# A change to a kernel

A Trainium2 kernel in raw Bass. Each change is traced through the code before it is run; then its result is given, and at the end why.

## The inputs

From the reference program:

~~~python
D_MODEL = 1024
BATCH = 1
SEQ = 256
DEPTH = 1
ATT_Q_HEADS = 8
ATT_KV_HEADS = 2
ATT_HEAD_DIM = 64
WINDOW = 128
ATT_BLOCK = 128
GLA_HEADS = 4
GLA_DK = 64
GLA_DV = 128
GLA_GATE_RANK = 16
GLA_GATE_NORMALIZER = 16.0
GLA_CHUNK = 64
N_EXPERTS = 32
TOP_K = 4
D_EXPERT = 1024
SWIGLU_LIMIT = 7.0
SWIGLU_ALPHA = 1.702
MOE_BLOCK = 128
NORM_EPS = 1e-6
ATT_WIDTH = ATT_Q_HEADS * ATT_HEAD_DIM
ATT_KV_WIDTH = ATT_KV_HEADS * ATT_HEAD_DIM
GLA_K_WIDTH = GLA_HEADS * GLA_DK
GLA_V_WIDTH = GLA_HEADS * GLA_DV
MIX_WIDTH = ATT_WIDTH + GLA_V_WIDTH
IN_SPLITS = (ATT_WIDTH, ATT_KV_WIDTH, ATT_KV_WIDTH, GLA_K_WIDTH, GLA_K_WIDTH, GLA_V_WIDTH, GLA_V_WIDTH, GLA_GATE_RANK)
IN_WIDTH = 2 * ATT_WIDTH + 2 * ATT_KV_WIDTH + 2 * GLA_K_WIDTH + 2 * GLA_V_WIDTH + GLA_GATE_RANK - ATT_WIDTH
HEAD_DIM = 64
NSA_HEADS = 4
NSA_W = NSA_HEADS * HEAD_DIM
NSA_CMP_LEN = 32
NSA_CMP_STRIDE = 16
NSA_CMP_HIDDEN = 256
NSA_SEL_BLOCK = 64
NSA_TOPN = 16
NSA_WINDOW = 512
MOBA_HEADS = 4
BIG = 1e9
def setup_inputs(seed=0):
    out = dict(first_inputs(seed))
    for name, value in second_inputs(seed + 1).items():
        if name != "x":
            out[name + "_2"] = value
    for name, value in third_inputs(seed + 2).items():
        if name != "x":
            out[name + "_3"] = value
    return out
def setup_inputs(seed=0):
    import zlib
    import numpy as np
    out = dict(_drawn_inputs(seed))
    spreads = {}
    factors = {'g_post_mix': 2.821,
     'g_post_ffn': 5.619,
     'sinks': 3.042,
     'b_mlp1': 4.62,
     'b_mlp2': 5.574,
     'c_3': 8.0,
     'w_ada_3': 8.0,
     'b_ada_3': 8.0,
     'norm1_3': 8.0,
     'norm2_3': 8.0,
     'w_in_3': 8.0,
     'w_ret_o_3': 8.0,
     'q_norm_3': 8.0,
     'kv_norm_3': 8.0,
     'w_uq_3': 8.0,
     'w_ukv_3': 8.0,
     'w_mla_o_3': 8.0,
     'w_out_3': 8.0,
     'w_grp_3': 8.0,
     'b_grp_3': 64.0,
     'w_exp_3': 8.0,
     'b_exp_3': 64.0,
     'w1_3': 8.0,
     'w3_3': 8.0,
     'w2_3': 8.0,
     'final_norm_3': 7.933}
    for name, (base, spread) in spreads.items():
        noise = np.random.default_rng([zlib.crc32(name.encode()), seed]).standard_normal(out[name].shape)
        drawn = base * np.exp(spread * noise) if base else spread * noise
        out[name] = __import__('jax').numpy.asarray(drawn.astype(out[name].dtype))
    for name, factor in factors.items():
        out[name] = (out[name] * factor).astype(out[name].dtype)
    return out
~~~

## The kernel

This version passes the check below. Parts that the changes do not touch are left out, as marked.

~~~python
from contextlib import ExitStack
import numpy as np
import concourse.bass as bass
from concourse import mybir
F32 = mybir.dt.float32
ALU = mybir.AluOpType
ACT = mybir.ActivationFunctionType
AX = mybir.AxisListType
P = 128
S = 256
NT = S // P
D = 1024
KT = D // P
E1, F1 = 32, 1024
# ... lines 15 to 17 left out
NCMP = 15
# ... lines 19 to 23 left out
BANK = 512
# ... lines 25 to 29 left out
PASSES = E1 + TOP1 * S // C1
C3 = 32
JOBS = 4
QUADS = E3 // JOBS
# ... lines 34 to 37 left out
THROUGH, ORDER, OF_PASS = 1, 1 + E1, 1 + 2 * E1
END1 = OF_PASS + PASSES + 2
OF_CHOICE = END1
COUNT3 = OF_CHOICE + PASSES + 2
THROUGH3 = COUNT3 + 1
QUAD_OF = THROUGH3 + QUADS
WORK_COLUMNS = QUAD_OF + PASSES3 + 2
NIOTA = 96
PART = 4
# ... lines 47 to 55 stand in the diff
    ("retT", [], 4), ("reto", [2, 2], 0), ("cqT", [], 3), ("uq", [4, 4], 0), ("ukv", [8], 0),
    ("mlaT", [], 4), ("mlao", [3, 1], 0), ("mergeT", [], 4), ("out3", [3, 1], 0),
# ... lines 58 to 60 left out
    first, end, first_slab, release, product, slab = {}, {}, {}, [], 0, 0
# ... lines 62 to 68 left out
        end[name] = product
    return first, end, first_slab, release
def constants():
    p, j = np.arange(P)[:, None], np.arange(2 * P)[None, :]
    rel = p + P - j
    window = np.where((rel >= 0) & (rel < P), 0.0, NEG)
    causal = np.where(rel >= 0, 0.0, NEG)
# ... lines 76 to 118 left out
def build(nc, I, out, rel_scratch):
    first, end, first_slab, release = product_plan()
    landed = landed_plan()
    with ExitStack() as ctx:
        def sb(name, shape):
            return ctx.enter_context(nc.sbuf_tensor(name, shape, F32))
        def sem(name):
            return ctx.enter_context(nc.semaphore(name))
        ring = sb("ring", [P, SLOTS, SLAB])
        X = sb("X", [P, NT, D])
# ... lines 129 to 131 left out
        Y = HTY[:, KT * S:].rearrange("p (a d) -> p a d", a=NT)
# ... lines 133 to 138 left out
        BIAS = sb("BIAS", [P, 8, S])
        BIASC = sb("BIASC", [P, NT, 4, NCMP])
# ... lines 141 to 149 left out
        work = ctx.enter_context(nc.sbuf_tensor("work", [P, WORK_COLUMNS], mybir.dt.int32))
# ... lines 151 to 187 left out
        att_stat = [{n: stat[:, 144 + 32 * b + 4 * i:148 + 32 * b + 4 * i]
                     for i, n in enumerate(("max", "shift", "sum", "inv", "sink"))} for b in range(2)]
        relv = Y[0:8, 1, 0:BANK]
        onehot = Y[0:33, 1, BANK:2 * BANK]
        slab_landed = [sem(f"slab_landed{i}") for i in range(SLOTS + EARLY)]
        product_ready, product_free = sem("product_ready"), sem("product_free")
        rel_consts_landed, consts_landed, first_landed = sem("rel_consts_landed"), sem("consts_landed"), sem("first_landed")
        vec_landed = [sem(f"vec_landed{i}") for i in range(GVSLOTS)]
        vec_used = sem("vec_used")
        zeros_ready, zeros_again = sem("zeros_ready"), sem("zeros_again")
        rel_stored, rel_landed = sem("rel_stored"), sem("rel_landed")
        moe1_params_landed = sem("moe1_params_landed")
        block2_params_landed, tables_landed = sem("block2_params"), sem("tables")
        x_landed, stored = sem("x_landed"), sem("stored")
        dve_step, act_step = sem("dve_step"), sem("act_step")
        var_ready, std_ready = sem("var_ready"), sem("std_ready")
        cond_ready, h1_ready, loglog_ready = (sem(n) for n in ("cond_ready", "h1_ready", "loglog_ready"))
        mix_ready, h2_ready, route_shift, route_exp, gates_ready = (sem(n) for n in (
            "mix_ready", "h2_ready", "route_shift", "route_exp", "gates_ready"))
        m1 = {n: sem("m1_" + n) for n in (
            "counted", "listed", "masked", "pick", "pick_back", "gather", "slots_read", "turn_tokens", "gather_read", "back", "back_read",
# ... lines 209 to 217 stand in the diff
            "turn_read", "down", "down_read", "back", "back_read", "sum", "step")}
        m3_landed = [sem(f"m3_landed{i}") for i in range(6)]
        m3_half_used = [sem(f"m3_half_used{h}") for h in range(2)]
        out_root = sem("out_root")
        x1_ready, blocks_ready, conv_gated, conv_ready, convln_ready, keep_ready, log_ready = (sem(n) for n in (
            "x1_ready", "blocks_ready", "conv_gated", "conv_ready", "convln_ready", "keep_ready", "log_ready"))
        y2_ready, relu_ready, x2_ready, u1_ready, cq_ready, rope_ready = (sem(n) for n in (
            "y2_ready", "relu_ready", "x2_ready", "u1_ready", "cq_ready", "rope_ready"))
        ret_scores, ret_decayed, ret_out, ret_copied, ret_ready, mlarope_ready = (sem(n) for n in (
            "ret_scores", "ret_decayed", "ret_out", "ret_copied", "ret_ready", "mlarope_ready"))
        ret_gated, merge_ready, u2_ready, final_ready, mla_ready, convsilu_ready = (sem(n) for n in (
            "ret_gated", "merge_ready", "u2_ready", "final_ready", "mla_ready", "convsilu_ready"))
        att = {n: sem("att_" + n) for n in (
            "scores", "scores_read", "shift", "probs", "turned", "turned_copied", "out", "out_read", "sink")}
        lin = {n: sem("lin_" + n) for n in ("spans", "span_exp", "spans_weighed", "parts", "part_exp", "parts_weighed", "merged")}
        sS, sP, sPT = carve(6400, 4, S), carve(7424, 4, S), carve(8448, 2, 4, P)
        BIASR, BIASCR, flip = carve(6400, 8, S), carve(8448, NT, 4, NCMP), carve(8704, P)
        ada_bias = [scr[0:6 * D // P, col:col + P] for col in (6144, 5120)]
# ... lines 236 to 240 left out
        GVV, GG = carve(2304, NT, BANK), carve(3328, NT, BANK)
        GA, GZ, GL, CUM = carve(4352, S), carve(4608, 2, S), carve(5120, 2, S), carve(5632, 2, S)
# ... lines 243 to 248 stand in the diff
        PICK, PICKG = borrow(3072, NT, C1), borrow(3136, NT, STRIPS1, C1)
        GT, EPLACE, MASK = borrow(3392, NT, E1), borrow(3456, NT, E1), borrow(3520, NT, E1)
# ... lines 251 to 254 left out
        OFFSET1, WORK = borrow(3980, PASSES + 2), borrow(5440, END1)
        KEY, LAST, KEPT, SWAP = borrow(4046, E1), borrow(4078, E1), borrow(4110, E1), borrow(5440 + END1, E1)
        CHOICE, MOVED = borrow(5440 + END1 + E1, PASSES + 2), borrow(5440 + END1 + E1 + PASSES + 2, PASSES + 2)
        least, star, gap = stat[:, 141:142], stat[:, 142:143], stat[:, 143:144]
        gatesT, b2row, GTWICE = borrow(4160, P), borrow(4416, BANK), borrow(4928, NT, 2, E1)
        m1_slabs = [shaped(ring[:, j, :], (2, 2 * F1)) for j in range(3)] + [
            MOD[:, 1:5, :].rearrange("p (k m) d -> p k (m d)", k=2), shaped(HTY[:, :], (4, D)), carve(9216, 4, D)]
        flat_h = H.rearrange("p a d -> p (a d)")
        KL, KN = shaped(flat_h[:, 0:D], (len(WIDE), 2, P)), shaped(flat_h[:, D:2 * D], (len(NARROW), 2, S))
        LD = shaped(HTY[:, 0:8 * S], (2, PART, S))
        AT = shaped(flat_h[:, D:2 * D], (4, S)), shaped(HTY[:, D:D + 4 * P], (4, P))
        NP = shaped(HTY[:, 0:D], (len(NARROW) * NT, 4, P // 2))
# ... lines 267 to 277 left out
        convw = carve(2944, 2, 32)
# ... lines 279 to 328 left out
        def bias_of(u, pair):
            kind, t, grp, nk, _ = units[u]
# ... lines 331 to 338 left out
        def values_of(u, kt, h):
            kind, _, grp, _, _ = units[u]
# ... lines 341 to 346 left out
            if kind == "win":
                return VW[:, kt, :]
            if kind == "moba":
# ... lines 350 to 363 left out
        block = ctx.enter_context(nc.Block())
        def kpn(ap):
# ... lines 366 to 372 stand in the diff
            at = [0]
            def slab():
                s = at[0]
                at[0] += 1
                if s >= SLOTS + EARLY:
                    sp.wait_ge(product_ready, release[s - SLOTS - (EARLY if s < 2 * SLOTS + EARLY else 0)])
                return s
            def load(s, dst, src):
                sp.dma_start(dst, src).then_inc(slab_landed[place(s)], 16)
# ... lines 382 to 385 left out
            with nc.allow_non_contiguous_dma("short vectors"):
                for dst, src in ((cvec[:, 0, :], I["c"][0].rearrange("(p k) -> p k", k=KT)),
                                 (cvec[:, 1, :], I["c_3"][0].rearrange("(p k) -> p k", k=KT)),
                                 (ada_bias[0], I["b_ada"][0].rearrange("(n c) -> n c", c=P)), (ident[:, :], I["c_ident"])):
                    sp.dma_start(dst, src).then_inc(first_landed, 16)
            sp.dma_start(X[:, :, :], I["x"][0].rearrange("(a p) n -> p a n", p=P)).then_inc(x_landed, 16)
            def ada_view(ap):
                return ap.rearrange("(p k) n -> p k n", k=KT)
            wide = list(range(0, 6 * D + 1, BANK))
# ... lines 395 to 399 left out
            def choice(position):
                return sp.value_load(work[0:1, bass.ds(position + ORDER, 1)], min_val=0, max_val=E1 - 1)
            def expert_slab(e, j, dst=None):
                if j < 4:
                    src = I["w_mlp1"][0][e][2 * P * j:2 * P * (j + 1), :].rearrange("(p k) n -> p k n", p=P)
                    sp.dma_start(m1_slabs[j] if dst is None else dst, src).then_inc(m1_landed[j], 16)
                else:
# ... lines 407 to 421 stand in the diff
                    sp.wait_ge(m1_slab_used[j], through)
                    expert_slab(own, j)
                if begin:
                    behind = choice(e + 1)
# ... lines 426 to 431 stand in the diff
                expert_slab(1, j, m1_arrivals[j])
# ... lines 433 to 448 stand in the diff
            for kv in range(2):
                s = slab()
# ... lines 451 to 466 left out
            for grp in range(2):
# ... lines 468 to 470 left out
                for half in range(2):
                    dst = shaped(places[place(s)][:, 2304:3072], (3, 4, 64))[:, :, :, 32 * half:32 * half + 32]
# ... lines 473 to 482 left out
            def expert_slab(q, j, dst=None, landed=None):
                dst = m3_slabs[j] if dst is None else dst
                landed = m3_landed[j] if landed is None else landed
                if j < 4:
                    k0, first_expert = 2 * BANK // 2 * (j // 2), JOBS * q + 2 * (j % 2)
                    for x, w in enumerate((w1, w3e)):
                        sp.dma_start(dst[:, :, x], w[bass.ds(first_expert, 2)][:, k0:k0 + BANK, :].rearrange("e (p k) n -> p e k n", p=P))\
                            .then_inc(landed, 16)
                else:
                    sp.dma_start(dst, w2.rearrange("(q e) (p c) n -> c q p e n", e=JOBS, c=2)[j - 4][bass.ds(q, 1)].rearrange("q p e n -> (q p) e n"))                        .then_inc(landed, 16)
            def arrivals(q):
                for j in range(2):
                    sp.wait_ge(moved[j], q + E1)
                    expert_slab(q, j, m3_arrivals[j])
            def next_quad(q, begin, arrivals_first=False):
                through = sp.value_load(work[0:1, bass.ds(q + (THROUGH3 - 1), 1)], min_val=1, max_val=PASSES3)
                sp.wait_ge(m3_half_used[1], through)
# ... lines 500 to 503 left out
                sp.wait_ge(m3["down"], through)
# ... lines 505 to 508 left out
            sp.wait_ge(merge_ready, NT)
# ... lines 510 to 512 left out
            sp.wait_ge(product_ready, end["out3"])
            for j in (3, 4, 5):
                expert_slab(0, j)
            sp.wait_ge(u2_ready, NT)
            expert_slab(1, 0, m3_arrivals[0])
            sp.wait_ge(product_ready, end["route3"])
            expert_slab(1, 1, m3_arrivals[1])
            sp.wait_ge(m3["counted"], 1)
            next_quad(1, True, arrivals_first=True)
            with sp.Fori(2, QUADS - 1) as q:
                next_quad(q, True)
            next_quad(QUADS - 1, False)
            for a in range(NT):
                sp.wait_ge(final_ready, a + 1)
                sp.dma_start(out[0][P * a:P * (a + 1), :], H[:, a, :]).then_inc(stored, 16)
            sp.wait_ge(stored, 16 * NT)
        @block.gpsimd
        def _(pool):
            n = [0]
            def const(dst, src, landed=consts_landed):
                n[0] += 1
                pool.dma_start(dst, src).then_inc(landed, 16)
            def row(ap):
                return ap.partition_broadcast(P)
            def vector(v):
                if v >= GVSLOTS:
                    pool.wait_ge(vec_used, v - GVSLOTS + 1)
                name = VECTORS[v]
                src = I[name] if name == "final_norm_3" else I[name][0]
# ... lines 542 to 548 stand in the diff
                                                   (KC[:, :, :], 0.0))):
                    pool.memset(area, value).then_inc(zeros_ready, 1)
                    pool.wait_ge(zeros_ready, i + 1)
                pool.wait_ge(slab_landed[place(first_slab["in1"])], landed[first_slab["in1"]])
                vector(1)
                vector(2)
                const(window[:, :], I["c_window"])
                const(causal[:, :], I["c_causal"])
                const(diag[:, :], I["c_diag"])
                const(same[:, :], I["c_same"])
                const(heads2[:, :], I["c_heads2"])
                const(tri[:, :], I["c_tri"])
                const(iota, I["c_iota"])
                const(wr1[:, :, :], kpn(I["w_router"][0]))
                const(wr3[:, :, 0:G3], kpn(I["w_grp_3"][0]))
                const(wr3[:, :, G3:], kpn(I["w_exp_3"][0]))
                const(wgu[:, :], I["w_gla_gate_up"][0])
                const(b_gate, I["b_gla_gate"][0].rearrange("(c p) -> p c", p=P))
                const(conv_bias, I["conv_dw_b_2"][0].rearrange("(c p) -> p c", p=P))
                const(cmp_pe, I["nsa_cmp_pe_2"][0].rearrange("a (j r) d -> (r d) a j", r=2))
                const(b_router, row(I["b_router"][0]))
                const(b_route3[:, 0:G3], row(I["b_grp_3"][0]))
                const(b_route3[:, G3:], row(I["b_exp_3"][0]))
                const(qn_row, row(I["q_norm_3"][0]))
                const(kvn_row, row(I["kv_norm_3"][0]))
                const(gla_norm, row(I["g_gla_norm"][0]))
                const(sinks, row(I["sinks"][0]))
                const(conv_g, row(I["conv_ln_g_2"][0]))
                const(conv_b, row(I["conv_ln_b_2"][0]))
                const(hgrn_g, row(I["hgrn_norm_g_2"][0]))
# ... lines 579 to 584 stand in the diff
            with nc.allow_non_contiguous_dma("every sixteenth distance"):
                for t in range(NT):
# ... lines 587 to 610 stand in the diff
            for kv in range(2):
                pool.dma_start(cmp_b1[kv], I["nsa_cmp_b1_2"][0][kv:kv + 1, :]).then_inc(block2_params_landed, 16)
# ... lines 613 to 618 left out
            pool.dma_start(decay, I["c_decay"].rearrange("p (h s) -> p h s", h=4)).then_inc(tables_landed, 16)
            pool.dma_start(ropes, I["c_ropes"].rearrange("p (h s) -> p h s", h=4)).then_inc(tables_landed, 16)
            for v in range(8, 11):
                vector(v)
            for j in range(2):
                pool.wait_ge(early_landed[j], 32 + 32)
                pool.sem_inc(moved[j], 1)
            pool.wait_ge(m3["counted"], 1)
            with pool.Fori(1, QUADS) as q:
                through = pool.value_load(work[0:1, bass.ds(q + (THROUGH3 - 1), 1)], min_val=1, max_val=PASSES3)
                for j in range(2):
                    pool.wait_ge(m3_landed[j], 32 * q)
                    pool.wait_ge(m3_half_used[0], through)
                    pool.sem_inc(moving, 1)
                    pool.tensor_copy(m3_slabs[j], m3_arrivals[j]).then_inc(moved[j], 1)
        @block.tensor
        def _(pe):
            done = [0]
            def bank():
                if done[0] >= PBANKS:
                    pe.wait_ge(product_free, done[0] - PBANKS + 1)
                return ps[:, done[0] % PBANKS, :]
            def close(mm):
                mm.then_inc(product_ready, 1)
                done[0] += 1
            def weights(s):
                pe.wait_ge(slab_landed[place(s)], landed[s])
# ... lines 646 to 722 left out
            def queries_of(u, pair):
                kind, t, grp, _, _ = units[u]
# ... lines 725 to 728 left out
            def keys_of(u, pair):
                kind, t, grp, nk, _ = units[u]
# ... lines 731 to 733 left out
            def scores(u):
                kind, t, grp, nk, _ = units[u]
# ... lines 736 to 747 left out
            def attend(u):
                kind, t, grp, nk, width = units[u]
# ... lines 750 to 822 left out
            pe.wait_ge(first_landed, 16 * n_first)
# ... lines 824 to 831 left out
            pe.wait_ge(rel_consts_landed, 16 * n_rel)
# ... lines 833 to 836 left out
            pe.wait_ge(product_free, end["h1T"])
# ... lines 838 to 859 left out
            b = bank()
            pe.wait_ge(product_free, end["in1"])
            pe.wait_ge(consts_landed, 16 * n_consts)
# ... lines 863 to 874 stand in the diff
                if i == 2:
                    linear_products(0)
# ... lines 877 to 882 left out
            turn(H, h2_ready)
# ... lines 884 to 886 left out
            b = bank()
# ... lines 888 to 893 left out
            close(mm)
# ... lines 895 to 900 left out
            def start_sums():
                pe.wait_ge(m1["gates_read"], 1)
                pe.wait_ge(moe1_params_landed, 64)
# ... lines 904 to 927 left out
                mm.then_inc(m1["back"], 1)
            def up(n, e):
# ... lines 930 to 942 stand in the diff
                    mm.then_inc(m1_slab_used[j], 1)
                for c in range(STRIPS1):
# ... lines 945 to 953 left out
            def down(n, e, j):
                if j == 4:
                    pe.wait_ge(m1["turn_read"], n + 1)
                pe.wait_ge(m1_landed[j], 16 * e + 16)
# ... lines 958 to 965 left out
                mm.then_inc(m1_slab_used[j], 1)
            def scatter(n, last=False):
# ... lines 968 to 973 left out
                mm.then_inc(m1["sum" if last else "scatter"], 1)
# ... lines 975 to 989 left out
            pe.sem_inc(m1["scatter"], 1)
# ... lines 991 to 1007 left out
            pe.wait_ge(product_free, end["x1T"])
# ... lines 1009 to 1020 left out
            for i in range(4):
# ... lines 1022 to 1025 left out
                if i in (1, 2):
                    features([col(wi, S), col(wi, S + P)])
                if i == 3:
# ... lines 1029 to 1034 stand in the diff
                weights(s)
                w = slot(s, 16, S)
                b = bank()
                for k in range(16):
                    for c in range(2):
                        pe.matmul(b[64 * c:64 * c + NCMP, 0:P], BLOCKS[:, kv, k, :], w[:, k, P * c:P * (c + 1)], start=k == 0, stop=False)
                r = 32 * (kv + 1)
                for c in range(2):
                    mm = pe.matmul(b[64 * c:64 * c + NCMP, 0:P], ones[r:r + 1, 0:NCMP], cmp_b1[kv][:, P * c:P * (c + 1)],
                                   start=False, stop=True)
                close(mm)
            pe.wait_ge(product_free, end["cmp2"] - 3)
            b = bank()
            for kv in range(2):
                mm = pe.transpose(b[:, P * kv:P * (kv + 1)], CMID[:, kv, :], ident[:, :])
            close(mm)
            pe.wait_ge(product_free, end["cmp2"] - 2)
            b = bank()
            for half in range(2):
                mm = mm_k(b[64 * half:64 * half + 64, 0:NCMP], lambda k: cw2[:, 0, k, :], lambda k: CHID[:, 0, k, :], 2)
# ... lines 1055 to 1057 left out
            pe.wait_ge(product_free, end["cmp2"])
# ... lines 1059 to 1207 left out
            def up(n, q, h):
                if h == 0:
                    pe.wait_ge(m3["gather_read"], 2 * n + 2)
                for j in (2 * h, 2 * h + 1):
                    if j < 2:
                        pe.wait_ge(moved[j], q + (1 + E1))
# ... lines 1214 to 1221 left out
            def scatter(n, last=False):
                pe.wait_ge(m3["back_read"], n + 1)
                pe.wait_ge(m3["down_read"], n + 1)
                for a in range(NT):
# ... lines 1226 to 1228 left out
                    if last:
                        mm.then_inc(m3["sum"], 1)
# ... lines 1231 to 1270 left out
        def _(act):
# ... lines 1272 to 1278 left out
            def product():
                g = done[0]
                act.wait_ge(product_ready, g + 1)
                done[0] += 1
                return ps[:, g % PBANKS, :]
            def read(dst, src, func=ACT.Copy, **kw):
                act.activation(dst, src, func, **kw).then_inc(product_free, 1)
            def two(b, n=S):
                return b[:, 0:2 * n].rearrange("p (c n) -> p c n", c=2)
# ... lines 1288 to 1315 left out
            def attention(u0, u1, between=lambda i: None):
                for u in range(u0, u1):
                    kind, t, grp, nk, _ = units[u]
# ... lines 1319 to 1358 left out
            def log_sigmoid_part(dst, src):
                step(act.activation(dst, src, ACT.Abs))
                step(act.activation(dst, dst, ACT.Exp, scale=-1.0))
                act.activation(dst, dst, ACT.Ln, bias=1.0).then_inc(loglog_ready, 1)
            act.wait_ge(first_landed, 16 * n_first)
# ... lines 1364 to 1371 left out
            act.wait_ge(rel_consts_landed, 16 * n_rel)
            b = product()
            read(relv, b[0:8, :])
            act.wait_ge(product_free, end["rel"])
            act.dma_start(rel_scratch, relv).then_inc(rel_stored, 16)
# ... lines 1377 to 1389 left out
            act.wait_ge(consts_landed, 16 * n_consts)
            b = product()
            act.activation(GZ[:, 0, :], b[:, 0:S], ACT.Identity, bias=b_gate[:, 0:1])
# ... lines 1393 to 1401 stand in the diff
                if i == 1:
                    decays(0)
# ... lines 1404 to 1433 left out
            def outputs(n):
                act.wait_ge(m1["scatter"], n + 1)
                act.wait_ge(m1_slab_used[5], n + 1)
# ... lines 1437 to 1455 left out
            act.wait_ge(m1["sum"], 1)
# ... lines 1457 to 1461 left out
            read(convw[:, :, 0:CONVW], two(product(), 32)[:, :, 0:CONVW])
# ... lines 1463 to 1475 left out
            read(CG[:, :, :], two(product()), ACT.Sigmoid)
            read(QH[:, :, :], two(product()))
# ... lines 1478 to 1483 stand in the diff
            act.wait_ge(log_ready, 1)
            act.activation(FH[:, :, :], FH[:, :, :], ACT.Sigmoid, scale=-1.0).then_inc(keep_ready, 1)
            for kv in range(2):
                b = product()
                act.activation(CMID[0:NCMP, kv, :], b[0:NCMP, 0:P], ACT.Gelu_apprx_tanh)
                read(CMID[64:64 + NCMP, kv, :], b[64:64 + NCMP, 0:P], ACT.Gelu_apprx_tanh)
            read(CHID[:, :, :, :], product()[:, 0:2 * P].rearrange("p (a c n) -> p a c n", a=2, c=2)[:, :, :, 0:NCMP])
            b = product()
            act.activation(KC[0:64, 0, :], b[0:64, 0:NCMP], ACT.Copy)
            read(KC[64:P, 1, :], b[64:P, 0:NCMP])
            read(VC[0:NCMP, :], product()[0:NCMP, 0:64])
# ... lines 1495 to 1593 left out
            for a in range(NT):
                act.wait_ge(m3["sum"], a + 1)
# ... lines 1596 to 1599 left out
        def _(dve):
# ... lines 1601 to 1610 left out
            def vector(ahead=0):
                v = vectors[0] + ahead
                dve.wait_ge(vec_landed[v % GVSLOTS], 16 * (v // GVSLOTS + 1))
                return GV[:, v % GVSLOTS, :]
# ... lines 1615 to 1653 left out
            def add_gated_norm(src, gate, semaphore, value):
# ... lines 1655 to 1676 left out
            def shift(u):
                kind, t, grp, nk, _ = units[u]
# ... lines 1679 to 1695 left out
            def finish(u):
                kind, t, grp, nk, width = units[u]
# ... lines 1698 to 1700 left out
                    step(dve.tensor_tensor(st["sum"], st["sum"], st["sink"], ALU.add))
                else:
                    step(dve.tensor_scalar(st["sum"], st["sum"], 1e-30, None, ALU.max))
# ... lines 1704 to 1710 left out
                dst = Y[:, t, at:at + 4 * width].rearrange("p (h d) -> p h d", h=4)
# ... lines 1712 to 1797 left out
            dve.wait_ge(x_landed, 16)
# ... lines 1799 to 1801 left out
            dve.wait_ge(product_free, first["ada1a"] + 5)
            gain_scale(1)
            for a in range(NT):
                step(dve.scalar_tensor_tensor(H[:, a, :], X[:, a, :], rstd[:, a:a + 1], MOD[:, 1, :], ALU.mult, ALU.mult))
            dve.wait_ge(product_free, end["ada1a"])
            for a in range(NT):
                tell(dve.tensor_tensor(H[:, a, :], H[:, a, :], MOD[:, 0, :], ALU.add), h1_ready, a + 1)
            dve.wait_ge(consts_landed, 16 * n_consts)
            dve.wait_ge(zeros_ready, 5)
            log_sigmoid_sums(1, GZ, GL[:, :, :], CUM, 1.0 / 16.0)
            def between_windows(i):
# ... lines 1813 to 1818 left out
                if i == 2:
                    weigh_parts(0, GQ, GK)
# ... lines 1821 to 1826 stand in the diff
            gain_gate(2)
            gain_scale(4)
            for a in range(NT):
                dve.wait_ge(product_free, end["out1"] - 2 * (NT - 1 - a))
                add_gated_norm_tile(H, 2, a)
                rms_modulate_tile(X, 3, 4, h2_ready, a)
# ... lines 1833 to 1844 left out
            def pick(e, offset, n, astep):
                astep(dve.tensor_copy(gcur.unsqueeze(2), GT[:, :, bass.ds(e, 1)]))
# ... lines 1847 to 1868 left out
            through = WORK[:, THROUGH:THROUGH + E1]
# ... lines 1870 to 1892 left out
            tell(dve.tensor_copy(work[:, 0:OF_PASS], WORK[:, 0:OF_PASS]), m1["counted"], 1)
# ... lines 1894 to 1919 left out
            step(dve.tensor_scalar(OFFSET1, iota[:, 0:PASSES + 2], float(C1), None, ALU.mult))
            def expert_of(n):
                return dve.value_load(work[0:1, n + OF_CHOICE:n + OF_CHOICE + 1] if isinstance(n, int) else work[0:1, bass.ds(n + OF_CHOICE, 1)],
                                      min_val=0, max_val=E1 - 1)
            def expert_pass(n):
                own = [0]
                def astep(ins):
                    own[0] += 1
                    ins.then_inc(m1["step"], 1)
                    dve.wait_ge(m1["step"], EXPERT_STEPS * n + own[0])
# ... lines 1930 to 1933 left out
                pick(expert_of(n + 1), OFFSET1[:, n + 1:n + 2] if isinstance(n, int) else OFFSET1[:, bass.ds(n + 1, 1)], n + 1, astep)
                activation(n, astep)
                assert own[0] == EXPERT_STEPS, own[0]
            expert_pass(0)
            n_passes = dve.value_load(work[0:1, 0:1], min_val=E1, max_val=PASSES)
# ... lines 1939 to 1944 stand in the diff
            step(dve.memset(CMID, 0.0))
            kct = KCT.rearrange("p a (m q r) -> p a q m r", q=8, r=2)
            for kv in range(2):
                for r in range(2):
                    for jh in range(2):
                        hs = slice(64 * r, 64 * r + 64)
                        ins = dve.tensor_tensor(
                            BLOCKS[hs, kv, 8 * jh:8 * jh + 8, :], kct[hs, kv, :, jh:jh + NCMP, r],
                            cmp_pe[hs, kv, 8 * jh:8 * jh + 8].unsqueeze(2).to_broadcast([64, 8, NCMP]), ALU.add)
# ... lines 1954 to 1958 left out
            for c in range(2):
                step(dve.tensor_scalar(CACC[:, c, :], CA[:, c, 0:S], convw[:, c, 0:1], conv_bias[:, c:c + 1], ALU.mult, ALU.add))
            dve.wait_ge(zeros_again, 2)
            log_sigmoid_sums(2, FH, HLOG[:, :, :], HCUM, 1.0)
            def taps(i):
                each = -(-(CONVW - 1) // n_nsa)
                for k in range(1 + each * i, min(CONVW, 1 + each * (i + 1))):
                    for c in range(2):
                        ins = dve.scalar_tensor_tensor(CACC[:, c, :], CA[:, c, k:k + S], convw[:, c, k:k + 1], CACC[:, c, :],
# ... lines 1968 to 1972 left out
            def between_units(i):
# ... lines 1974 to 1982 left out
                    weigh_parts(1, QH, FH)
                if i == 4:
# ... lines 1985 to 1990 stand in the diff
            dve.wait_ge(product_free, end["ada3b"])
            for a in range(NT):
# ... lines 1993 to 1998 left out
            add_layer_norm(H, (end["out2"] - 2, end["out2"]), lambda a: dve.sem_inc(y2_ready, 1))
# ... lines 2000 to 2005 left out
            add_layer_norm(H, (end["ff2"], end["ff2"]), lambda a: rms_modulate_tile(X, 0, 1, u1_ready, a))
            dve.wait_ge(tables_landed, 32)
            for i, r in enumerate((RQ, RK)):
# ... lines 2009 to 2057 left out
            dve.sem_inc(mla_ready, 1)
# ... lines 2059 to 2077 left out
            for a in range(NT):
                own = INGROUP[:, a, 0:E3].rearrange("p (g e) -> p g e", g=G3)
# ... lines 2080 to 2121 left out
            tell(dve.tensor_copy(work[:, COUNT3:QUAD_OF], WORK3[:, 0:1 + QUADS]), m3["counted"], 1)
# ... lines 2123 to 2143 left out
            def quad_of(n):
                return dve.value_load(work[0:1, n + QUAD_OF:n + QUAD_OF + 1] if isinstance(n, int) else work[0:1, bass.ds(n + QUAD_OF, 1)],
                                      min_val=0, max_val=QUADS - 1)
            dve.wait_ge(m3["gather"], 2)
            pick(JOBS * quad_of(1), OFFSET3[:, 1:2], 1, step)
            def quad_pass(n):
                own = [0]
                def astep(ins):
                    own[0] += 1
                    ins.then_inc(m3["step"], 1)
                    dve.wait_ge(m3["step"], QUAD_STEPS * n + own[0])
# ... lines 2155 to 2188 left out
~~~

## The check

Each version is built for the chip and then run in the instruction-level simulator with its race detector on. The run must end, and the outputs must be finite and agree with the reference within bounds. A version can fail by a data race, a semaphore race, a deadlock, NaN or inf, wrong values, a read of memory that it has not written, or a refusal by the build. The simulator fills memory that was never written with NaN and refuses most reads of bytes that still belong to an earlier tile. The race detector takes semaphore waits and drains, with what follows from them, as order. Queue order serves between TensorE's matmuls and transposes, except in the row-tile case below; on another engine it does not order a compute instruction's write after an earlier compute instruction's read, whatever the distance. It also counts as data races, when nothing orders them, two engines on one PSUM bank and 32-partition quadrant, reads included; two matmuls from different row tiles of one tiling mode into one bank and quadrant; and two Pool instructions in which different Q7 cores both read or both write the same 16 partitions, the cores being counted from each operand's start partition. A wait on an engine's compute instruction covers its earlier compute instructions. Most reads of SBUF or PSUM bytes last written under another tensor's name are refused, padding included.

## Change 1, to the kernel above

~~~diff
--- before.py
+++ after.py
@@ -47,9 +47,9 @@
 WIDE, NARROW = (128, 64, 32, 16), (8, 4)
 LEVELS = WIDE + NARROW
 STAGES = [
-    ("ada1a", [2] * 4, 0), ("rel", [], 1), ("h1T", [], 4), ("in1", [2, 3, 2, 2, 2], 0), ("gate1", [], 1), ("flip", [], 5),
+    ("ada1a", [2] * 4, 0), ("rel", [], 1), ("h1T", [], 4), ("in1", [2, 3, 2, 2, 2], 0), ("gate1", [], 1),
     ("ada1b", [2] * 6, 7), ("ada1c", [2] * 2, 2), ("mix1T", [], 4), ("out1", [3, 1], 0), ("h2T", [], 4), ("route1", [], 1), ("rank1", [], 1),
-    ("x1T", [], 4), ("convw", [], 1), ("in2", [4, 3, 2, 2, 2, 2], 0), ("cmp2", [1, 1], 3), ("ada3", [2] * 6, 7), ("ada3b", [2] * 2, 3),
+    ("x1T", [], 4), ("convw", [], 1), ("in2", [4, 3, 2, 2, 2, 2], 0), ("flip", [], 5), ("cmp2", [1, 1], 3), ("ada3", [2] * 6, 7), ("ada3b", [2] * 2, 3),
     ("ada3c", [2] * 3, 1), ("ada3d", [2], 0), ("pw2", [], 1), ("mix2T", [], 4), ("out2", [3, 1], 0), ("y2T", [], 4), ("ff1", [2] * 8, 0),
     ("ff2", [1] * 8, 0),
     ("u1T", [], 4), ("in3", [2] * 10, 0), ("gates3", [2] * 4, 0),
@@ -209,9 +209,10 @@
             "up", "up_read", "glu", "sig", "hidden", "turn", "turn_read", "gates_turned", "gates_read", "down_read",
             "scatter", "sum", "sum_read", "step")}
         m1_slab_used = [sem(f"m1_slab_used{j}") for j in range(6)]
-        moved, moving = [sem(f"moved{j}") for j in range(2)], sem("moving")
+        moved, moving = [sem(f"moved{j}") for j in range(4)], sem("moving")
         early_landed = slab_landed[SLOTS:]
         m1_landed = [sem(f"m1_landed{i}") for i in range(6)]
+        m1_half_landed, x_stored = sem("m1_half_landed"), sem("x_stored")
         m1_row_landed = sem("m1_row_landed")
         m3 = {n: sem("m3_" + n) for n in (
             "counted", "listed", "masked", "pick", "pick_back", "gather", "gather_read", "sil", "hidden", "turn",
@@ -243,6 +244,8 @@
         XG, XS, GPT = carve(0, KT, C1), carve(256, S), carve(512, S)
         aT = carve(768, 2, P)
         m1_arrivals = [carve(1024 + SLAB * j, 2, 2 * F1) for j in range(2)]
+        m1_half_arrivals = [X.rearrange("p a d -> p (a d)"), BIAS.rearrange("p h s -> p (h s)")]
+        x_scratch = nc.dram_tensor("x_scratch", (S, D), F32, kind="Internal").ap().rearrange("(a p) n -> p a n", p=P)
         b1row, YS = borrow(1024, BANK), borrow(1536, BANK)
         glu, lin1, sig, aS = borrow(2048, S), borrow(2304, S), borrow(2560, S), borrow(2816, S)
         PASSED1, EMORE = borrow(1536, PASSES // 2 + 1, E1), borrow(1536, E1, S // C1)
@@ -366,7 +369,7 @@
             return ap.rearrange("(k p) n -> p k n", p=P)
         def slot(s, k, n, off=0):
             return shaped(places[place(s)][:, off:off + k * n], (k, n))
-        n_first, n_rel, n_consts = 4, 3, 24
+        n_first, n_rel, n_consts = 4, 2, 24
         first_gains = (2, 3, 0, 1)
         @block.sync
         def _(sp):
@@ -407,15 +410,17 @@
                     sp.dma_start(m1_slabs[j].rearrange("p (t k) n -> p t k n", t=2),
                                  I["w_mlp2"][0][e][BANK * (j - 4):BANK * (j - 3), :].rearrange("(t p k) n -> p t k n", t=2, p=P))\
                         .then_inc(m1_landed[j], 16)
+            def expert_half(e, k, dst):
+                src = I["w_mlp1"][0][e][4 * P:6 * P, :].rearrange("(p k) n -> p k n", p=P)
+                sp.dma_start(dst, src[:, k, :]).then_inc((m1_landed[2], m1_half_landed)[k], 16)
             def expert_row(e):
                 sp.dma_start(b1row[0:P:32, :], I["b_mlp1"][0][bass.ds(e, 1), :].rearrange("e (c n) -> (e c) n", c=4))\
                     .then_inc(m1_row_landed, 16)
             def next_expert(e, begin):
                 through = sp.value_load(work[0:1, bass.ds(e + (THROUGH - 1), 1)], min_val=1, max_val=PASSES)
                 own = choice(e)
-                for j in (2, 3):
-                    sp.wait_ge(m1_slab_used[j], through)
-                    expert_slab(own, j)
+                sp.wait_ge(m1_slab_used[3], through)
+                expert_slab(own, 3)
                 sp.wait_ge(m1["up"], through)
                 expert_row(own)
                 for j in (4, 5):
@@ -426,6 +431,9 @@
                     for j in range(2):
                         sp.wait_ge(moved[j], e + 1)
                         expert_slab(behind, j, m1_arrivals[j])
+                    for k in range(2):
+                        sp.wait_ge(moved[2 + k], e + 1)
+                        expert_half(behind, k, m1_half_arrivals[k])
             sp.wait_ge(mix_ready, 1)
             expert_slab(0, 5)
             for j in range(2):
@@ -433,16 +441,23 @@
             sp.wait_ge(product_ready, end["out1"])
             for j in range(2):
                 sp.dma_start(m1_slabs[j], I["w_mlp1"][0][0][2 * P * j:2 * P * (j + 1), :].rearrange("(p k) n -> p k n", p=P)).then_inc(early_landed[j], 16)
-            expert_slab(0, 2)
+            for k in range(2):
+                expert_half(0, k, m1_slabs[2][:, k, :])
             sp.wait_ge(h2_ready, NT)
             expert_slab(0, 3)
             expert_row(0)
+            sp.dma_start(x_scratch, X[:, :, :]).then_inc(x_stored, 16)
+            expert_half(1, 1, m1_half_arrivals[1])
             sp.wait_ge(product_ready, end["route1"])
             expert_slab(0, 4)
+            sp.wait_ge(x_stored, 16)
+            expert_half(1, 0, m1_half_arrivals[0])
             sp.wait_ge(m1["counted"], 1)
             with sp.Fori(1, E1 - 1) as e:
                 next_expert(e, True)
             next_expert(E1 - 1, False)
+            sp.wait_ge(moved[2], E1)
+            sp.dma_start(X[:, :, :], x_scratch).then_inc(x_landed, 16)
             n_passes = sp.value_load(work[0:1, 0:1], min_val=E1, max_val=PASSES)
             sp.wait_ge(m1["up"], n_passes)
             column_slabs(I["w_in_2"][0], [0, 512, 908, 1420, 1932, 2444, 2956])
@@ -542,7 +557,6 @@
                 pool.dma_start(GV[:, v % GVSLOTS, :], row(src)).then_inc(vec_landed[v % GVSLOTS], 16)
             with nc.allow_non_contiguous_dma("short vectors"):
                 vector(0)
-                const(flip, I["c_flip"], rel_consts_landed)
                 const(onehot, I["c_onehot"], rel_consts_landed)
                 const(tab[0:32, :], I["rel_bias_2"].rearrange("h b -> b h"), rel_consts_landed)
                 for i, (area, value) in enumerate(((tab[32:33, :], 1.0), (ones[:, :], 1.0), (BD[:, :, :, :], 0.0),
@@ -579,6 +593,33 @@
             assert n[0] == n_rel + n_consts
             pool.wait_ge(product_free, end["h1T"])
             pool.memset(KN, 0.0).then_inc(zeros_ready, 1)
+            vector(3)
+            pool.wait_ge(h2_ready, NT)
+            for a in range(NT):
+                for half in range(2):
+                    r = E1 * (2 * a + half)
+                    pool.dma_start(b2row[r:r + E1, :], I["b_mlp2"][0][:, BANK * half:BANK * (half + 1)]).then_inc(moe1_params_landed, 16)
+            for j in range(2):
+                pool.wait_ge(early_landed[j], 16 + 16)
+                pool.sem_inc(moved[j], 1)
+            for k, landed_half in enumerate((m1_landed[2], m1_half_landed)):
+                pool.wait_ge(landed_half, 16)
+                pool.sem_inc(moved[2 + k], 1)
+            pool.wait_ge(m1["counted"], 1)
+            with pool.Fori(1, E1) as e:
+                through = pool.value_load(work[0:1, bass.ds(e + (THROUGH - 1), 1)], min_val=1, max_val=PASSES)
+                for j in range(2):
+                    pool.wait_ge(m1_landed[j], 16 * e)
+                    pool.wait_ge(m1_slab_used[j], through)
+                    pool.sem_inc(moving, 1)
+                    pool.tensor_copy(m1_slabs[j], m1_arrivals[j]).then_inc(moved[j], 1)
+                for k, landed_half in enumerate((m1_landed[2], m1_half_landed)):
+                    pool.wait_ge(landed_half, 16 * e + 16)
+                    pool.wait_ge(m1_slab_used[2], through)
+                    pool.sem_inc(moving, 1)
+                    pool.tensor_copy(m1_slabs[2][:, k, :], m1_half_arrivals[k]).then_inc(moved[2 + k], 1)
+            pool.wait_ge(m1["sum"], 1)
+            pool.dma_start(flip, I["c_flip"]).then_inc(rel_landed, 16)
             pool.wait_ge(rel_stored, 16)
             rs = rel_scratch
             pool.dma_start(BIASR, bass.AP(rs.tensor, 0, [[1, P], [BANK, 8], [1, S]])).then_inc(rel_landed, 16)
@@ -587,24 +628,6 @@
                     for h in range(4):
                         pool.dma_start(BIASCR[:, t, h, :], bass.AP(rs.tensor, 159 - P * t + BANK * h, [[1, P], [16, NCMP]]))\
                             .then_inc(rel_landed, 16)
-            vector(3)
-            pool.wait_ge(h2_ready, NT)
-            for a in range(NT):
-                for half in range(2):
-                    r = E1 * (2 * a + half)
-                    pool.dma_start(b2row[r:r + E1, :], I["b_mlp2"][0][:, BANK * half:BANK * (half + 1)]).then_inc(moe1_params_landed, 16)
-            for j in range(2):
-                pool.wait_ge(early_landed[j], 16 + 16)
-                pool.sem_inc(moved[j], 1)
-            pool.wait_ge(m1["counted"], 1)
-            with pool.Fori(1, E1) as e:
-                through = pool.value_load(work[0:1, bass.ds(e + (THROUGH - 1), 1)], min_val=1, max_val=PASSES)
-                for j in range(2):
-                    pool.wait_ge(m1_landed[j], 16 * e)
-                    pool.wait_ge(m1_slab_used[j], through)
-                    pool.sem_inc(moving, 1)
-                    pool.tensor_copy(m1_slabs[j], m1_arrivals[j]).then_inc(moved[j], 1)
-            pool.wait_ge(m1["sum"], 1)
             pool.dma_start(cw2, I["nsa_cmp_w2_2"][0].rearrange("a (c p) n -> p a c n", p=P)).then_inc(block2_params_landed, 16)
             pool.dma_start(pww, kpn(I["conv_pw_w_2"][0])).then_inc(block2_params_landed, 16)
             pool.dma_start(convrow, I["conv_dw_w_2"][0]).then_inc(block2_params_landed, 16)
@@ -863,12 +886,6 @@
             for c in range(2):
                 mm = pe.matmul(b[:, S * c:S * (c + 1)], wgu[:, P * c:P * (c + 1)], GA[0:16, :], start=True, stop=True)
             close(mm)
-            pe.wait_ge(rel_landed, 16 * (1 + 4 * NT))
-            for i in range(4):
-                b = bank()
-                close(pe.matmul(b, flip, BIASR[:, 2 * i:2 * i + 2, :], start=True, stop=True))
-            b = bank()
-            close(pe.matmul(b[:, 0:NT * 4 * NCMP], flip, BIASCR, start=True, stop=True))
             def rest_of_modulation(i):
                 for x in range(2):
                     modulation("ada1b", 0, 4 + 2 * i + x)
@@ -930,13 +947,15 @@
                 if not (isinstance(n, int) and n == 0):
                     pe.wait_ge(m1["up_read"], n)
                 for j in range(4):
-                    if j < 2:
+                    if j < 3:
                         pe.wait_ge(moved[j], e + 1)
                     else:
                         if j == 3:
                             pe.wait_ge(m1_row_landed, 16 * e + 16)
                         pe.wait_ge(m1_landed[j], 16 * e + 16)
                     for i in range(2):
+                        if 2 * j + i == 5:
+                            pe.wait_ge(moved[3], e + 1)
                         for c in range(STRIPS1):
                             mm = pe.matmul(ps[C1 * c:C1 * (c + 1), 0, :], XG[:, 2 * j + i, :],
                                            m1_slabs[j][:, i, BANK * c:BANK * (c + 1)], start=j + i == 0, stop=False)
@@ -1029,6 +1048,12 @@
                     tokens(lambda k: wi[:, k, 0:S], S)
                 if i in (0, 3):
                     tokens(lambda k: wi[:, k, S:2 * S], S)
+            pe.wait_ge(rel_landed, 16 * (2 + 4 * NT))
+            for i in range(4):
+                b = bank()
+                close(pe.matmul(b, flip, BIASR[:, 2 * i:2 * i + 2, :], start=True, stop=True))
+            b = bank()
+            close(pe.matmul(b[:, 0:NT * 4 * NCMP], flip, BIASCR, start=True, stop=True))
             pe.wait_ge(blocks_ready, 1)
             for kv in range(2):
                 s = first_slab["cmp2"] + kv
@@ -1393,9 +1418,6 @@
             read(GZ[:, 1, :], b[:, S:2 * S], ACT.Identity, bias=b_gate[:, 1:2])
             act.wait_ge(product_free, end["gate1"])
             log_sigmoid_part(GL[:, :, :], GZ[:, :, :])
-            for i in range(4):
-                read(BIAS[:, 2 * i:2 * i + 2, :], two(product()))
-            read(BIASC[:, :, :, :].rearrange("p t h n -> p (t h n)"), product()[:, 0:NT * 4 * NCMP])
             def rest_of_modulation(i):
                 modulation(0, 4 + 2 * i)
                 modulation(0, 5 + 2 * i)
@@ -1478,6 +1500,9 @@
             read(FH[:, :, :], two(product()))
             read(IH[:, :, :], two(product()))
             read(GH[:, :, :], two(product()), ACT.Sigmoid)
+            for i in range(4):
+                read(BIAS[:, 2 * i:2 * i + 2, :], two(product()))
+            read(BIASC[:, :, :, :].rearrange("p t h n -> p (t h n)"), product()[:, 0:NT * 4 * NCMP])
             act.wait_ge(conv_gated, 1)
             act.wait_ge(product_free, end["in2"])
             log_sigmoid_part(HLOG[:, :, :], FH[:, :, :])
@@ -1821,6 +1846,7 @@
                     weigh_spans(0, GQ, GK)
                 if i == 3:
                     merge(0, end["ada1b"])
+            dve.wait_ge(rel_stored, 16)
             attention(0, n_window, between_windows)
             dve.wait_ge(product_free, end["ada1c"])
             head_norm(0, Y[:, :, BANK:], GG[:, :, :], P, 1)
@@ -1939,6 +1965,7 @@
             with dve.Fori(1, n_passes) as n:
                 expert_pass(n)
             gain_gate(5)
+            dve.wait_ge(x_landed, 32)
             add_gated_norm(Y, 5, m1["sum_read"], NT)
             dve.sem_inc(x1_ready, 1)
             dve.wait_ge(product_free, end["in2"])
@@ -1985,6 +2012,7 @@
                     weigh_spans(1, QH, FH)
                 if i == 6:
                     merge(1, end["ada3"])
+            dve.wait_ge(product_free, end["flip"])
             attention(n_window, n_window + n_nsa, between_units)
             dve.wait_ge(product_free, end["ada3b"] - 1)
             head_norm(1, Y[:, :, 768:], GH[:, :, :], 64, 2)
~~~

### Trace

1. The hunks in order.
- STAGES: "flip" (5 products) moves from after gate1 to after in2.
- Semaphores: `moved` goes from 2 to 4; `m1_half_landed` and `x_stored` are new.
- Views: `m1_half_arrivals` over X and BIAS; DRAM `x_scratch`.
- `n_rel` goes from 3 to 2.
- SP: `expert_half` on `m1_landed[2]` / `m1_half_landed`; `next_expert` loads only slab 3 directly and queues halves of the expert behind; expert 0 and 1 halves, X store, X reload.
- Pool: flip const removed; the expert loop moves ahead of the bias loads and copies two halves more; flip, BIASR and BIASCR load after `m1["sum"]`.
- PE: flip products moved; `up` waits `moved[2]`, `moved[3]`.
- ACT: the five BIAS/BIASC reads move behind GH.
- DVE: waits on `rel_stored`, `x_landed` 32 and `end["flip"]`.

2. Shapes. `expert_half` takes `src[:, k, :]` from rows 512..767 seen as (p k) n, so [128, 2048]. X flattened is 2·1024 = 2048 columns and BIAS 8·256 = 2048. `m1_slabs[2][:, k, :]` is 2048 columns too. All are F32 SBUF, so the Pool copies are legal.

3. Product order. PE closes the in2 products, then four flip products and one BIASC product, then cmp2. ACT reads CG, QH, FH, IH, GH, then `BIAS[:, 2 * i:2 * i + 2, :]` four times and BIASC, then CMID. STAGES lists in2, flip [5], cmp2. The three orders agree, and `log_sigmoid_part(HLOG...)` still waits `end["in2"]`, which is met earlier. No slab belongs to flip, so slab numbering is unchanged.

4. rel counts. `const(..., rel_consts_landed)` remains for onehot and tab, two, so `n_rel = 2` fits. `rel_landed` receives flip 1 + BIASR 1 + 4·NT = 8 BIASCR, ten DMAs, and PE waits `16 * (2 + 4 * NT)` = 160, the full sum.

5. Could the Y area holding `relv` be overwritten before the store? The store increments `rel_stored`, and `dve.wait_ge(rel_stored, 16)` stands before `attention(0, n_window, ...)`, whose `finish` writes Y. The removed flip path used to supply that order; the new wait replaces it.

6. Could BIASR at scratch 6400..8447 and flip at 8704 meet `m1_arrivals[1]`? SLAB equals 2·2·1024 = 4096, so that arrival covers 5120..9215. Pool waits `m1["sum"]` before the loads. PE's sum follows its last passes, which waited on `moved[1]`, so the copies that read the arrival are done. Block 2 tensors on those columns are in left-out lines; nothing printed conflicts.

7. X life. `sp.wait_ge(h2_ready, NT)` precedes the store, so the DVE writes of X are covered. The half for expert 1 goes into X after `sp.wait_ge(x_stored, 16)`, so the store's read has finished. Reload: `sp.wait_ge(moved[2], E1)`. `moved[2]` gets 1 from `sem_inc` and 31 from e = 1..31, total 32 = E1, so the last copy out of X is complete. DVE waits `x_landed` 32 before `add_gated_norm(Y, 5, ...)`. The first X load gave 16, which DVE waited for before mix, long before the reload. This closes.

8. BIAS life. The DMA for expert 1 writes BIAS after h2. ACT writes BIAS only after the in2 products, behind the MoE sum and hence behind all `moved[3]` copies. DVE reads it after `product_free >= end["flip"]`. This closes.

9. Loop on the halves, steady state. At e = 1, Pool waits `16 * 1 + 16` = 32 (expert 0 plus expert 1), waits `m1_slab_used[2] >= through`, copies, and `moved[2]` becomes 2. SP at e = 1 waits `moved[2 + k] >= 2`, then loads expert 2; count 48. A middle trip e = 15 needs 256 = 16 loads. Last, e = 31: SP loaded it at e = 30 after `moved >= 31`; count 512 = 16·31 + 16. Here each load is issued only after the previous one was waited for, so only one is in flight per semaphore.

10. First trip on the halves. Can the wait for expert 0 be met by something else? SP issues `expert_half(0, k, m1_slabs[2][:, k, :])`, incrementing `m1_landed[2]` and `m1_half_landed`. Then it waits `h2_ready`, issues expert slab 3, the row and the X store, and directly `expert_half(1, 1, m1_half_arrivals[1])`, which increments `m1_half_landed` as well. Pool does `pool.wait_ge(landed_half, 16)` and `pool.sem_inc(moved[2 + k], 1)`, on which PE bases `pe.wait_ge(moved[3], e + 1)` for expert 0.

11. Does anything make the expert 0 half land before the expert 1 half is issued? SP waits between the two only on `h2_ready`, a DVE product of the first block that does not read `m1_slabs[2]`. No SP wait names `m1_half_landed`. Pool's wait for 16 does not feed SP before that issue. So both DMAs may be in flight on one semaphore, and 16 can be reached by a mix, say 10 increments of the first and 6 of the second. The Trainium skill's DMA page describes exactly this: two DMAs in flight on one semaphore let a wait for the first pass before it has fully landed, and it asks for one semaphore per in-flight slot. Issue order on SP's queue does not help, since completion is not FIFO per issuing engine.

12. For k = 0, `expert_half(1, 0, ...)` comes after `sp.wait_ge(x_stored, 16)`. That waits for another DMA, the X store, issued later than expert 0's half; as a semaphore wait it names only the store. By the same page the strongly ordered increment is per SDMA engine, so the chip might give some order here, but no wait on `m1_landed[2]` does. Also `product_ready >= end["route1"]` does not depend on the slab. This one is weaker; the k = 1 case has no such wait at all.

13. Contrast with the neighbouring slabs 0 and 1: expert 0 uses `early_landed[j]`, while expert 1's arrivals use `m1_landed[j]`, and Pool waits `16 * e`. Those two in-flight loads sit on different semaphores. Slab 3's second load waits `m1_slab_used[3]`, which follows its first landing. Only the halves share.

14. Deadlock check. Pool now runs the expert loop before the rel loads; PE no longer waits `rel_landed` ahead of block 1, so no cycle appears. SP at the end of trip e waits `moved[2 + k] >= e + 1`, whose Pool copy needs `m1_slab_used[2]` and a load already issued in trip e − 1. This closes. `moving` is raised four times per trip instead of two; no printed line waits on it.

15. Weighing. Counts, order of products, X and BIAS lifetimes and the loop close. The fault is the first wait for 16 on `m1_half_landed`, which expert 0's and expert 1's loads can jointly meet, on every schedule unordered by any printed wait. The forecast is a semaphore race reported at Pool's `pool.wait_ge(landed_half, 16)`, before any data value is judged.

Verdict before the run: it fails with a semaphore race (chance of passing: 13 in 100).

### Result

The version failed with a semaphore race.

~~~text
SemaphoreRace: Pool (I-599) waits for semaphore $177 m1_half_landed >= 16, which can be met by SP (I-98) (incremented it to 16) and also by SP (I-103) (incremented it to 32): on hardware the wait may pass after either.
~~~

## Trying a fix

Steps 10 and 11 found it: in the message, I-98 is likely expert 0's half raising `m1_half_landed` to 16, and I-103 expert 1's, raising it to 32, against Pool's wait for 16. Step 12's `m1_landed[2]` is the weaker case, since its second issue already stands behind the wait on `x_stored`; the fix gives both second issues a wait.

~~~diff
--- before.py
+++ after.py
@@ -448,8 +448,10 @@
             expert_row(0)
             sp.dma_start(x_scratch, X[:, :, :]).then_inc(x_stored, 16)
+            sp.wait_ge(m1_half_landed, 16)
             expert_half(1, 1, m1_half_arrivals[1])
             sp.wait_ge(product_ready, end["route1"])
             expert_slab(0, 4)
             sp.wait_ge(x_stored, 16)
+            sp.wait_ge(m1_landed[2], 16)
             expert_half(1, 0, m1_half_arrivals[0])
             sp.wait_ge(m1["counted"], 1)
~~~

SP now issues each half of expert 1 only after expert 0's half has given its full 16, so the later increments follow the ones that Pool's wait counts. No count changes, and the waited loads are already issued and need nothing further, so no cycle arises. The remaining risk is a second fault hidden behind this one, likely in the left-out uses of the scratch columns, X or BIAS. Chance of passing: 77 in 100.

The patched version passed the check.

The run confirms that the reported race is gone and that no second fault shows in the simulator; the patched version was not run on a chip. The patch cures the fault by real order. It gives up the overlap of expert 0's k = 1 half with the same half of expert 1, and SP's later issues queue behind. Whether the second issue on `m1_landed[2]`, which already stood behind the wait on `x_stored`, needs the added wait was not tested alone. A semaphore of its own for expert 0's half would keep the overlap.

## Why change 1 failed

For a wait for at least a count, an increment that it did not count is safe when it is ordered after the wait or after the increments counted; expert 1's increments of `m1_half_landed` were ordered after neither. Before the change a reload of slab 2 waited for `m1_slab_used[2]`, so PE had already waited for the earlier landing.

A chip can give wrong values: the DMA page of the Trainium skill reports stale reads on trn2 when two DMAs in flight share a semaphore. PE could then multiply by a half of expert 0's slab that has not fully landed.

The trace in hindsight. The forecast was right, and steps 10 and 11 decided it. Step 1 is loose in "loads only slab 3 directly": that holds of slabs 2 and 3, while `next_expert` still loads slabs 4 and 5 directly. Step 6 is false in placing the other tensors on those columns in left-out lines: the printed `sS, sP, sPT = carve(6400, 4, S), carve(7424, 4, S), carve(8448, 2, 4, P)` lies on the columns of BIASR, BIASCR and flip, and only its uses are left out. Step 14 misplaces the wait on `rel_landed` that the change took away: it stood inside block 1, after the gate1 product, not ahead of that block. The patched version's pass settles, for the simulator, the doubts about product order, X, BIAS and deadlock. The weaker k = 0 case in step 12 was never reported; the patched version gives it a wait too.

To carry over. When a load is added on the semaphore of an earlier load, check that its increments are ordered after the wait that counts the earlier load, or after that load's own increments; otherwise add a wait that orders them, give one of the loads its own semaphore or wait for the full sum.
